# A change to a kernel

A Trainium2 kernel in raw Bass. Each change is traced through the code before it is run; then its result is given, and at the end why.

## The inputs

From the reference program:

~~~python
D_MODEL = 2048
BATCH = 1
SEQ = 256
DEPTH = 2
DEC_BATCH = 8
DEC_SEQ = 1
PAST_LEN = 2048
PAGE_SIZE = 128
N_A_LAYERS = DEPTH // 2
N_B_LAYERS = DEPTH - N_A_LAYERS
RMS_EPS = 1e-6
D_POOL = D_MODEL
POOL_WINDOWS = (2, 4, 8, 16)
N_POOL_GROUPS = len(POOL_WINDOWS)
POOL_GROUP_DIM = D_POOL // N_POOL_GROUPS
POOL_STATE = max(POOL_WINDOWS) - 1
HEAD_DIM = 128
DIL_PATTERNS = ((128, 1), (512, 4), (2048, 16))
N_DIL_GROUPS = len(DIL_PATTERNS)
HEADS_PER_GROUP = D_MODEL // 256
N_KV_HEADS = HEADS_PER_GROUP // 2
KV_DIM = N_KV_HEADS * HEAD_DIM
DIL_BLOCK = 128
MAX_WINDOW = max(w for w, _ in DIL_PATTERNS)
N_MEM = 256
MEM_HEADS = 4
MEM_HEAD_DIM = 128
MEM_DIM = MEM_HEADS * MEM_HEAD_DIM
D_FF = -(-8 * D_MODEL // (3 * 256)) * 256
kernel_name = 'yoco_pool_dilated_mem_decoder_step'
~~~

The reference program's inputs, by name, type and shape:

~~~text
x_prompt: float32 [1, 256, 2048]
x_sample: float32 [8, 1, 2048]
mem_prompt: float32 [1, 256, 2048]
state_pool: float32 [1, 8, 15, 2048]
cache_win_k: float32 [8, 2048, 4, 128]
cache_win_v: float32 [8, 2048, 4, 128]
cache_mem_k: float32 [2, 8, 256, 4, 128]
cache_mem_v: float32 [2, 8, 256, 4, 128]
norm_mix: float32 [2, 2048]
norm_mem_q: float32 [2, 2048]
norm_mem_kv: float32 [2, 2048]
norm_ffn: float32 [2, 2048]
pool_w_in: float32 [1, 2048, 2048]
pool_w_group: float32 [1, 4, 512, 512]
pool_scale: float32 [1, 2048]
pool_w_out: float32 [1, 2048, 2048]
norm_kv: float32 [2048]
w_k_shared: float32 [2048, 512]
w_v_shared: float32 [2048, 512]
dil_w_q: float32 [1, 2048, 3072]
dil_w_o: float32 [1, 1024, 2048]
mem_w_q: float32 [2, 2048, 512]
mem_w_k: float32 [2, 2048, 512]
mem_w_v: float32 [2, 2048, 512]
mem_w_o: float32 [2, 512, 2048]
ffn_w_gate: float32 [2, 2048, 5632]
ffn_w_up: float32 [2, 2048, 5632]
ffn_w_down: float32 [2, 5632, 2048]
norm_final: float32 [2048]
~~~

## The kernel

This version passes the check below. Parts that the changes do not touch are left out, as marked.

~~~python
from contextlib import ExitStack
import numpy as np
import concourse.bass as bass
from concourse import mybir
F32 = mybir.dt.float32
F32R = mybir.dt.float32r
ALU = mybir.AluOpType
ACT = mybir.ActivationFunctionType
AX = mybir.AxisListType
P = 128
D = 2048
DC = D // P
TP = 256
TS = 8
T = TP + TS
FF = 5632
FC = FF // P
MEMD = 512
NH_MEM = 4
KVH = 4
# ... lines 21 to 23 left out
PAST = 2048
WIN_KEYS = 128
NST = 15
# ... lines 27 to 30 left out
NSPLIT = 4
PARTS = (16, 16, 12)
GAIN = {"memkv": (0, 16), "mix": (32, 48), "memq": (64, 80), "ffn": (96, 112), "kv": (128,), "final": (144,),
        "scale": (160,)}
PHASES = [
    ("memload", 0, 4),
# ... lines 37 to 46 stand in the diff
    ("y", 0, 6),
]
N0, G0 = {}, {}
_n = _g = 0
for _name, _nb, _ni in PHASES:
    N0[_name], G0[_name] = _n, _g
# ... lines 53 to 55 left out
TURN0, _t = {}, 0
for _name, _nb, _ni in PHASES:
    if _nb == 0:
        TURN0[_name] = _t
        _t += _ni
CACHED = [(("mem", 0), 7), (("mem", 1), 8), (("x", 0), 4), (("x", 1), 1), (("x", 2), 3), (("state", 0), 2)]
for _l in range(2):
    CACHED += [((f"mk{_l}", i), s) for i, s in enumerate((9, 10, 5, 9))]
    CACHED += [((f"mv{_l}", i), s) for i, s in enumerate((0, 1, 2, 9))]
    if _l == 0:
        CACHED += [(("dk", b), (b - 1) % 5 if b else 6) for b in range(TS)]
        CACHED += [(("dv", b), (b + 7) % 5) for b in range(TS)]
# ... lines 68 to 71 left out
    CACHED_LAND[_k] = _c[_s]
H0 = {"p": 0, "z": 8, "m0": 16, "f0": 21, "dil": 43, "m1": 52, "f1": 57}
GEN = {"memkv0": 0, "mix0": 1, "memq0": 2, "ffn0": 3, "kv": 4, "mix1": 5, "memq1": 6, "ffn1": 7}
E0 = {"m0": 0, "dil": NH_MEM + 2, "m1": NH_MEM + 2 + NH + 2}
SC0 = {"m0": 0, "dil": TS, "m1": 2 * TS}
VU0 = {"m0": 0, "dil": TS, "m1": 2 * TS}
# ... lines 78 to 83 stand in the diff
    ctx = ExitStack()
    with ctx:
        def sb(name, shape, dt=F32):
            return ctx.enter_context(nc.sbuf_tensor(name, shape, dt))
        def sem(name):
            return ctx.enter_context(nc.semaphore(name))
# ... lines 90 to 103 left out
        att = sb("att", [P, 16 * T])
# ... lines 105 to 107 left out
        KT = kv_flat[:, 0:KVH * T].rearrange("p (h t) -> p h t", h=KVH)
        V = kv_flat[:, KVH * T:KVH * T + 2 * MEMD].rearrange("p (c k) -> p c k", c=2)
        mask = sb("mask", [P, NG, 2 * P])
        ident = sb("ident", [P, P])
        ones = sb("ones", [P, P])
        gains = sb("gains", [P, 176])
        R = sb("R", [P, T])
        Rc = sb("Rc", [P, 3])
# ... lines 116 to 118 left out
        tmp = sb("tmp", [P, 2360])
# ... lines 120 to 131 left out
        upF = tmp[:, 4 * T:6 * T].rearrange("p (m t) -> p m t", m=2)
        UP = TP + 16
        U, Ta, Tb = (tmp[:, i * 2 * UP:(i + 1) * 2 * UP].rearrange("p (m t) -> p m t", m=2) for i in range(3))
        wsum = tmp[:, 6 * UP:6 * UP + 128].rearrange("p (m b) -> p m b", m=DC)
        ut = tmp[:, 6 * UP + 128:6 * UP + 128 + DC * 23].rearrange("p (m t) -> p m t", m=DC)
        usm = tmp[:, 2200:2216].rearrange("p (m b) -> p m b", m=2)
        us2 = tmp[:, 2216:2232].rearrange("p (m b) -> p m b", m=2)
        invc = tmp[:, 2232:2296].rearrange("p (g t) -> p g t", g=4)
        stage = att[:, 0:1024]
        stage2 = att[:, 1024:2048]
        stage_m = tmp[:, 0:1024]
# ... lines 143 to 149 stand in the diff
        Pm = tmp[:, 0:1024].rearrange("p (a q j) -> p a q j", a=2, q=2)
        PTm = tmp[:, 1024:1536].rearrange("p (k t) -> p k t", k=2)
        PsD = tmp[:, 0:774].rearrange("p (b g j) -> p b g j", b=2, g=NG)
        PsDf = tmp[:, 0:774].rearrange("p (b j) -> p b j", b=2)
        PTzD = tmp[:, 776:1544].rearrange("p (g b k h) -> p g b k h", g=NG, b=TS, k=KVH)
        PTzM = tmp[:, 1808:2064].rearrange("p (k b h c) -> p k b h c", k=2, b=TS, h=NH_MEM)
        Os = tmp[:, 1552:1808].rearrange("p (b d) -> p b d", b=2)
        Vrep = tmp[:, 2064:2320].rearrange("p (b d) -> p b d", b=2)
# ... lines 158 to 163 stand in the diff
        ident_in, gains_in, mask_in = sem("ident_in"), sem("gains_in"), sem("mask_in")
        raw_in = [sem(f"raw_in{i}") for i in range(NSPLIT)]
        hi_ready, lo_ready = sem("hi_ready"), sem("lo_ready")
        half_used = sem("half_used")
        turned = sem("turned")
        acc_free = sem("acc_free")
        high_ready, low_ready = sem("high_ready"), sem("low_ready")
        xs_ready = sem("xs_ready")
        h_ready = sem("h_ready")
        ssq_ready, stat_ready, std_ready = sem("ssq_ready"), sem("stat_ready"), sem("std_ready")
        silu_ready = sem("silu_ready")
        zeros_ready = sem("zeros_ready")
        s_ready, s_free = sem("s_ready"), sem("s_free")
        nb_ready, e_ready, p_ready = sem("nb_ready"), sem("e_ready"), sem("p_ready")
        t_ready, pt_ready = sem("t_ready"), sem("pt_ready")
        o_ready, os_ready = sem("o_ready"), sem("os_ready")
        scored = sem("scored")
        kt_ready, kt_free = sem("kt_ready"), sem("kt_free")
        qz_ready = sem("qz_ready")
        v_used = sem("v_used")
        cached_in = [sem(f"cached_in{i}") for i in range(11)]
        y_ready = sem("y_ready")
        y_out = [sem("y_out0"), sem("y_out1")]
        rms_ready = sem("rms_ready")
# ... lines 188 to 193 stand in the diff
            seen = {}
            def following(eng, which):
                seen[which.name] = seen.get(which.name, 0) + 1
                eng.wait_ge(which, seen[which.name])
            return following
        def kcols(w, k0, nk, c0, nco):
            return w[k0 * P:(k0 + nk) * P, c0:c0 + nco].rearrange("(k p) c -> p k c", p=P)
        def pair_block(w, j, i):
            return kcols(w, 8 * i, 8, 256 * j, 256)
        def quad_block(w, i, k0=0):
            return kcols(w, k0, 4, 512 * i, 512)
        def weight_source(n):
# ... lines 206 to 209 left out
            if name[:4] == "memv":
                return kcols(a["mem_w_v"][int(name[4])], 4 * i, 4, 0, 512)
            if name == "win":
                return pair_block(a["pool_w_in"][0], i // 2, i % 2)
            if name == "grp":
                return a["pool_w_group"][0, i].rearrange("(k p) c -> p k c", p=P)
            if name == "wout":
                return pair_block(a["pool_w_out"][0], i // 2, i % 2)
            if name[:2] == "mq":
                return pair_block(a["mem_w_q"][int(name[2])], i // 2, i % 2)
            if name[:2] == "mo":
                return quad_block(a["mem_w_o"][int(name[2])], i)
# ... lines 222 to 228 stand in the diff
            if name == "do":
                return kcols(a["dil_w_o"][0], 0, 8, 256 * i, 256)
            layer, kind, part = int(name[1]), name[2], int(name[3])
            f0 = sum(PARTS[:part])
            if kind == "g":
                w = a["ffn_w_gate"] if i % 4 < 2 else a["ffn_w_up"]
                return kcols(w[layer], 8 * (i % 2), 8, (f0 + 2 * (i // 4)) * P, 256)
            if part < 2:
                return kcols(a["ffn_w_down"][layer], f0 + 8 * (i % 2), 8, 256 * (i // 2), 256)
            return kcols(a["ffn_w_down"][layer], f0 + 4 * (i % 3), 4, 512 * (i // 3), 512)
# ... lines 239 to 256 left out
        def load_cached(eng, key):
# ... lines 258 to 266 left out
            elif kind == "x":
                eng.dma_start(cached(key)[0:TS, :], a["x_sample"][:, 0, :]).then_inc(done, 16)
            elif kind == "state":
                eng.dma_start(cached(key)[0:TS * NST, :], a["state_pool"][0].rearrange("b t c -> (b t) c")).then_inc(done, 16)
# ... lines 271 to 274 left out
            else:
                src = a["cache_win_k" if kind == "dk" else "cache_win_v"][i].rearrange("t h d -> t (h d)")
                for g, d in enumerate(DILS):
                    rows = src[PAST - WIN_KEYS * d:PAST, :].rearrange("(p q) c -> p q c", q=d)[:, 0, :]
                    eng.dma_start(cached(key, g), rows).then_inc(done, 16)
        def cached_landed(eng, key):
            eng.wait_ge(cached_in[CACHED_SLOT[key]], CACHED_LAND[key])
        def landed(eng, n, more=0):
            eng.wait_ge(raw_in[n % NSPLIT], more * 4 + 16 * (n // NSPLIT + 1))
        xg = xs_flat[:, 0:DC * T].rearrange("p (m t) -> p m t", m=DC)
        def output_item(k):
            c, j = divmod(k, 2)
            rows, dst = (P, raw[:, c, :]) if c < 2 else (TS, att[0:TS, 0:D])
            g = G0["y"] + k
            banks = ab if c == 1 else acc
# ... lines 290 to 293 left out
        def _(eng):
            def load_block(n):
# ... lines 296 to 298 left out
                eng.dma_start(raw_as(n % NSPLIT, src.shape[1]), src).then_inc(raw_in[n % NSPLIT], 16)
            def loop_blocks(name, turns, per, source):
                with eng.Fori(0, turns) as i:
                    for j in range(per):
# ... lines 303 to 305 left out
                        eng.dma_start(raw_as(n % NSPLIT, src.shape[1]), src).then_inc(raw_in[n % NSPLIT], 16)
# ... lines 307 to 315 left out
            eng.dma_start(ident[:, :], a["c_ident"]).then_inc(ident_in, 16)
# ... lines 317 to 347 left out
        def _(eng):
# ... lines 349 to 353 left out
            def upto(n):
                while at[0] <= min(n, NBLOCKS - 1):
                    hi(at[0])
                    at[0] += 1
            def root(k, width=T, cols=0):
                eng.wait_ge(stat_ready, k)
                if width:
                    last = nc.scalar.activation(std[:, 0:width], ab[:, 3, 0:width], ACT.Sqrt, bias=eps[:, :], scale=1.0 / D)
                if cols:
                    last = nc.scalar.activation(stdc[:, 0:2], ab[:, 3, 300:302], ACT.Sqrt, bias=eps[:, :], scale=1.0 / D)
                if cols == 3:
                    last = nc.scalar.activation(stdc[0:TS, 2:3], ab[0:TS, 3, 302:303], ACT.Sqrt, bias=eps[0:TS, :],
                                                scale=1.0 / D)
                last.then_inc(std_ready, 1)
            def softmax_exp(parts):
                following(eng, nb_ready)
                for out, in_, b, d in parts:
# ... lines 371 to 376 stand in the diff
            def memory_keys_turned(l, b):
                eng.wait_ge(kt_ready, KT0[f"m{l}"] + b + 1)
                src = ab[:, 0:2, :] if b < 4 else acc[:, 2 * (G0[f"mq{l}"] % 2):2 * (G0[f"mq{l}"] % 2) + 2, :]
                nc.scalar.copy(KTm(b).rearrange("p h j -> p (h j)"), src.rearrange("p b c -> p (b c)")).then_inc(kt_free, 1)
            def memory_queries(l):
# ... lines 382 to 385 left out
                root(STAT[f"memq{l}"])
# ... lines 387 to 411 left out
            def ffn(l):
                for part in range(3):
                    n, g, turns = N0[f"f{l}g{part}"], G0[f"f{l}g{part}"], PARTS[part] // 2
                    def turn(i):
# ... lines 416 to 420 left out
                        eng.wait_ge(acc_free, 2 * i + (g + 1))
# ... lines 422 to 440 left out
            eng.wait_ge(acc_free, G0["xload"] + 1)
# ... lines 442 to 453 left out
            for gi in range(4):
                upto(N0["grp"] + gi + 2)
                for j in range(2):
                    g = G0["grp"] + 2 * gi + j
                    eng.wait_ge(half_used, 2 * (N0["grp"] + gi) + 1 + j)
                    eng.wait_ge(h_ready, 8 + (2 * gi - 1 + j if gi else 0))
                    eng.wait_ge(acc_free, g)
                    for m in range(2):
                        c = GAIN["scale"][0] + 4 * gi + 2 * j + m
                        last = nc.scalar.activation(zF[:, j, m, :], acc[:, 2 * (g % 2) + m, 0:T], ACT.Copy, scale=gains[:, c:c + 1])
                    last.then_inc(acc_free, 1)
            memory_queries(0)
# ... lines 466 to 482 stand in the diff
            def dil_keys(b):
                if b == 2:
                    eng.wait_ge(s_ready, NH_MEM + NH)
                if b >= 4:
                    eng.wait_ge(scored, SC0["dil"] + b - 3)
                nc.scalar.copy(KTb(b)[:, :, P].rearrange("p (g k) -> p g k", g=NG),
                               KT[:, :, TP + b].rearrange("p (o k) -> p o k", o=1).to_broadcast([P, NG, KVH]))
                for part in range(2):
                    g = gk + 2 * b + part
                    eng.wait_ge(turned, TURN0["dk"] + 2 * b + part + 1)
# ... lines 493 to 514 left out
            for k in range(1, 6, 2):
                eng.wait_ge(turned, TURN0["y"] + k + 1)
                if k == 1:
                    eng.wait_ge(rms_ready, 1)
                rows, dst, src, r = output_item(k)
                nc.scalar.activation(dst, src, ACT.Copy, scale=r).then_inc(y_out[1], 1)
        @block.tensor
        def _(eng):
# ... lines 523 to 527 left out
            def item_free(g, more=0):
                if g >= 2:
                    eng.wait_ge(acc_free, more + (g - 1))
# ... lines 531 to 536 left out
            def xtile(k, width=T):
                return xs[:, k, 0, 0:width], xs[:, k, 1, 0:width]
            def htile(k, width=T):
                h, k = (hA, k) if k < 8 else (hB, k - 8)
                return h[:, k, 0, 0:width], h[:, k, 1, 0:width]
            def xs_wait(gen):
                return lambda k: eng.wait_ge(xs_ready, 16 * GEN[gen] + k + 1)
            def h_wait(base):
                return lambda k: eng.wait_ge(h_ready, base + k // 2 + 1) if k % 2 == 0 else None
            def pair_item(n, g, nb, tile, ready=None, nmore=0, gmore=0, width=T, after_first=None, halves=None):
                item_free(g, gmore)
                for i in range(nb):
                    block_ready(n + i, nmore)
                    for k in range(8):
                        if ready is not None:
                            ready(8 * i + k)
                        for m in range(2):
                            last = products(acc[:, 2 * (g % 2) + m, 0:width], (n + i) % NSPLIT, k * 256 + m * P,
                                            tile(8 * i + k, width), i == k == 0, i == nb - 1 and k == 7)
                        if k % 4 == 3:
                            last.then_inc(half_used, 1)
                            if halves is not None and 2 * i + k // 4 in halves:
                                halves[2 * i + k // 4]()
                    if i == 0 and after_first is not None:
                        after_first()
            def pair_phase(name, items, nb, tile, ready=None, width=T, after_first=None):
                for j in range(items):
                    pair_item(N0[name] + nb * j, G0[name] + j, nb, tile, ready if j == 0 else None, width=width,
                              after_first=after_first if j == 0 else None)
# ... lines 566 to 583 left out
            def value_phase(name, samples, tile=None):
                n, g = N0[name], G0[name]
                item_free(g)
                if samples:
                    item_free(g + 1)
                for i in range(4):
                    block_ready(n + i)
                    s = (n + i) % NSPLIT
                    for c in range(3 if samples else 2):
                        out, t0, tn = (acc[:, 2 * (g % 2) + c, :], c * P, P) if c < 2 else (acc[0:TS, 2 * ((g + 1) % 2), :], TP, TS)
                        for k in range(4):
                            x_hi, x_lo = (part[:, t0:t0 + tn] for part in (tile or xtile)(4 * i + k))
                            w_hi, w_lo = whi[:, s, k * 512:(k + 1) * 512], wlo[:, s, k * 512:(k + 1) * 512]
                            mm(out, x_hi, w_hi, start=i == k == 0, stop=False)
                            mm(out, x_hi, w_lo, start=False, stop=False)
# ... lines 599 to 604 stand in the diff
                    last = nc.tensor.transpose(acc[0:rows, 2 * (g % 2) + j // 4, (j % 4) * P:(j % 4) * P + n],
                                               src, ident[0:src.shape[0], 0:src.shape[0]])
                last.then_inc(turned, 1)
            def statistics(k, width=T, cols=0):
                eng.wait_ge(ssq_ready, k)
                for m in range(2 if width else 0):
                    last = mm(ab[:, 3, 0:width], ones[:, :], ssq[:, m, 0:width], start=m == 0, stop=m == 1)
                for c in range(cols):
                    tn = P if c < 2 else TS
                    for m in range(2):
                        last = mm(ab[0:tn, 3, 300 + c:301 + c], ssq[:, m, c * P:c * P + tn], ones[:, 0:1],
                                  start=m == 0, stop=m == 1)
                last.then_inc(stat_ready, 1)
            def mem_attention(l):
# ... lines 619 to 621 left out
                def scores(h):
                    eng.wait_ge(acc_free, g + h // 2 + 1)
# ... lines 624 to 646 left out
                def turn_keys(b):
                    key = (f"mk{l}", b // 2)
                    cached_landed(eng, key)
                    if b == 4:
                        eng.wait_ge(acc_free, g + 1)
                    elif b:
                        eng.wait_ge(kt_free, k0 + b)
                    rows = cached(key).rearrange("p (b k c) -> p b k c", b=2, k=2)
# ... lines 655 to 660 left out
                def sample_scores(q):
                    eng.wait_ge(qz_ready, l + 1)
                    eng.wait_ge(kt_free, k0 + TS)
# ... lines 664 to 675 left out
                def sample_values(q, between=None):
# ... lines 677 to 679 left out
                    for k in range(2):
                        for h in range(NH_MEM):
                            for b in range(4 * q, 4 * q + 4):
                                rows = cached((f"mv{l}", b // 2)).rearrange("p (b k c) -> p b k c", b=2, k=2)
# ... lines 684 to 690 left out
                def turn_outputs(q):
                    following(eng, os_ready)
                    nc.tensor.transpose(ab[:, q, TP:TP + P], Os[:, q, :], ident[:, :]).then_inc(t_ready, 1)
                pair_item(n, g, 2, xtile, xs_wait(f"memq{l}"), after_first=lambda: statistics(STAT[f"memq{l}"]),
                          halves={b: lambda b=b: turn_keys(b) for b in range(4)})
                pair_item(n + 2, g + 1, 2, xtile,
                          halves={0: lambda: (scores(0), scores(1)), 1: lambda: turn_keys(4),
# ... lines 698 to 710 left out
                weigh(3)
                sample_values(0)
                turn_samples(1)
                sample_values(1, lambda: turn_outputs(0))
                turn_outputs(1)
            hd = H0["dil"]
# ... lines 717 to 723 stand in the diff
                       start=True, stop=True)
                for g in range(NG):
                    last = mm(ab[:, 2, g * P:(g + 1) * P], qd[:, a_, g, hh, 0:P], KT[:, kv, 0:P], start=True, stop=True)
                last.then_inc(s_ready, 1)
            def dil_turn(h):
                following(eng, p_ready)
                if h:
                    eng.wait_ge(h_ready, hd + h)
                for j, c in enumerate((TP, 0, P)):
                    last = nc.tensor.transpose(ab[:, 3, j * P:(j + 1) * P], Pn[:, c:c + P], ident[:, :])
                last.then_inc(t_ready, 1)
            def dil_out(h):
# ... lines 736 to 738 left out
                mm(ab[:, 3, P:TP], V[:, 1, v], PT[:, TP:TP + P], start=False, stop=True).then_inc(o_ready, 1)
# ... lines 740 to 745 left out
            def dil_sample_scores(q):
                eng.wait_ge(acc_free, gk + 8 * q + 8)
# ... lines 748 to 779 left out
            def dil_turn_outputs(q):
                following(eng, os_ready)
                nc.tensor.transpose(acc[:, q, 0:P], Os[:, q, :], ident[:, :]).then_inc(t_ready, 1)
# ... lines 783 to 814 left out
            pair_item(N0["memk0"], G0["memk0"], 2, xtile, xs_wait("memkv0"), width=TP)
            statistics(STAT["mem"], TP, 2)
            pair_item(N0["memk0"] + 2, G0["memk0"] + 1, 2, xtile, width=TP)
            def memory_keys_out(l):
                eng.wait_ge(acc_free, G0[f"memk{l}"] + 2)
# ... lines 820 to 823 left out
            pair_phase("memk1", 2, 2, htile, lambda k: eng.wait_ge(low_ready, k // 2 + 1), TP)
            for c in range(3):
                cached_landed(eng, ("x", c))
                rows = cached(("x", c))
# ... lines 828 to 831 left out
                else:
                    item_free(G0["xt"] + 4)
                    for m in range(DC):
                        last = nc.tensor.transpose(acc[:, 2 * ((G0["xt"] + 4) % 2), TS * m:TS * (m + 1)],
                                                   rows[0:TS, m * P:(m + 1) * P], ident[0:TS, 0:TS])
                    last.then_inc(turned, 1)
            cached_landed(eng, ("state", 0))
            for j in range(2):
                turn_item(G0["st"] + j, [(P, m, TS * NST, cached(("state", 0))[0:TS * NST, (8 * j + m) * P:(8 * j + m + 1) * P])
                                         for m in range(8)])
            value_phase("memv1", False, htile)
            memory_keys_out(1)
# ... lines 844 to 852 stand in the diff
                    turns = PARTS[part] // 2
                    if part == 0:
                        pair_item(N0[g_], G0[g_], 2, xtile, xs_wait(f"ffn{l}"), after_first=lambda: statistics(STAT[f"ffn{l}"]))
                        pair_item(N0[g_] + 2, G0[g_] + 1, 2, xtile)
                        with eng.Fori(1, turns) as i:
                            for j in range(2):
                                pair_item(N0[g_] + 2 * j, G0[g_] + j, 2, xtile, nmore=4 * i, gmore=2 * i)
                    else:
                        pair_loop(g_, turns, 2, xtile)
                    base = H0[f"f{l}"] + sum(PARTS[:part]) // 2
                    if part < 2:
                        pair_loop(d_, 4, 2, htile, h_wait(base))
                    else:
                        for q in range(4):
                            quad_item(N0[d_] + 3 * q, G0[d_] + 2 * q, 3, htile, h_wait(base) if q == 0 else None)
            def mem_layer(l):
                mem_attention(l)
                eng.wait_ge(h_ready, H0[f"m{l}"] + 5)
                for i in range(4):
# ... lines 872 to 889 stand in the diff
            eng.wait_ge(h_ready, hd + NH + 1)
            pair_phase("do", 8, 1, htile)
            mem_layer(1)
            for k in range(6):
                c, j = divmod(k, 2)
                g = G0["y"] + k
                eng.wait_ge(y_ready, 4 * j + 4)
                if k == 3:
                    statistics(STAT["final"], 0, 3)
                if k < 2:
                    item_free(g)
                elif k == 3:
                    eng.wait_ge(std_ready, STAT["final"])
                elif k > 3:
                    eng.wait_ge(y_out[k % 2], 1)
                rows, t0 = (P, c * P) if c < 2 else (TS, TP)
# ... lines 906 to 908 left out
                last.then_inc(turned, 1)
        @block.vector
        def _(eng):
# ... lines 912 to 918 left out
            def upto(n):
                while at[0] <= min(n, NBLOCKS - 1):
                    lo(at[0])
                    at[0] += 1
            def block_used(n, more=0, half=2):
                eng.wait_ge(half_used, more * 2 + (2 * n + half))
            def banks(g, width=T):
                return acc[:, 2 * (g % 2):2 * (g % 2) + 2, 0:width]
            def columns(g):
                return acc[:, 2 * (g % 2):2 * (g % 2) + 2, :].rearrange("p b (s c) -> p (b s) c", c=P)
            def twice(ap):
                return ap.rearrange("p (o t) -> p o t", o=1).to_broadcast([P, 2, ap.shape[1]])
            def rms(k, width=T, cols=0, signal=None):
                eng.wait_ge(std_ready, k)
                if width:
                    v.reciprocal(R[:, 0:width], std[:, 0:width])
                if cols:
                    v.reciprocal(Rc[:, 0:2], stdc[:, 0:2])
                if cols == 3:
                    last = v.reciprocal(Rc[0:TS, 2:3], stdc[0:TS, 2:3])
                    if signal is not None:
                        last.then_inc(signal, 1)
                eng.drain()
            def split_x(gain, m0, width=T):
# ... lines 943 to 947 left out
                for m in (m0, m0 + 1):
                    v.scalar_tensor_tensor(out=dst(m, 1), in0=x[:, m, 0:width], scalar=gains[:, gain + m:gain + m + 1],
                                           in1=dst(m, 0).bitcast(F32), op0=ALU.mult, op1=ALU.subtract).then_inc(xs_ready, 1)
            def add_x(g, m0, gain=None):
                dst = x[:, m0:m0 + 2, :]
                v.tensor_tensor(dst, banks(g), dst, ALU.add).then_inc(acc_free, 1)
# ... lines 954 to 965 left out
            def stage_item(g, k, rows, width=2 * 512):
                dst = (stage_u, stage2, stage_m, stage_u)[k]
                flat = acc[0:rows, 2 * (g % 2):2 * (g % 2) + 2, :].rearrange("p b c -> p (b c)")
                v.tensor_copy(dst[0:rows, 0:width], flat[:, 0:width]).then_inc(acc_free, 1)
            v.memset(ones[:, :], 1.0)
            v.memset(eps[:, :], EPS)
            v.memset(ab[:, :, :], 0.0).then_inc(zeros_ready, 1)
            for c in range(2):
                for j in range(2):
                    eng.wait_ge(turned, TURN0["memload"] + 2 * c + j + 1)
                    v.tensor_copy(x[:, 8 * j:8 * j + 8, c * P:(c + 1) * P], columns(G0["memload"] + 2 * c + j)).then_inc(acc_free, 1)
            eng.wait_ge(turned, TURN0["xload"] + 1)
            v.tensor_copy(gains[:, :], acc[:, 2 * (G0["xload"] % 2), 0:176]).then_inc(acc_free, 1)
# ... lines 979 to 985 left out
            def memory_keys(l, ahead):
                for j in range(2):
                    block_used(N0[f"memk{l}"] + 2 * j + 1)
                    g = G0[f"memk{l}"] + j
                    v.tensor_tensor(mKT[:, l, 2 * j:2 * j + 2, :], banks(g, TP), twice(R[:, 0:TP]), ALU.mult).then_inc(acc_free, 1)
                    upto(ahead + 2 * j if l == 0 else ahead + 1)
            def memory_values(l):
# ... lines 993 to 996 left out
                last.then_inc(acc_free, 1)
                eng.wait_ge(turned, TURN0[f"memkt{l}"] + 1)
# ... lines 999 to 1004 left out
            for c in range(3):
                for j in range(2 if c < 2 else 1):
                    g = G0["xt"] + 2 * c + j
                    eng.wait_ge(turned, TURN0["xt"] + 2 * c + j + 1)
                    if c < 2:
                        v.tensor_copy(x[:, 8 * j:8 * j + 8, c * P:(c + 1) * P], columns(g)).then_inc(acc_free, 1)
                    else:
                        v.tensor_copy(x[:, :, TP:T], acc[:, 2 * (g % 2), 0:P].rearrange("p (m b) -> p m b", b=TS)).then_inc(acc_free, 1)
            upto(N0["memv1"] + 2)
            for j in range(2):
                g = G0["st"] + j
                eng.wait_ge(turned, TURN0["st"] + j + 1)
                for q in range(2):
                    w = 2 << (2 * j + q)
                    rows = columns(g)[:, 4 * q:4 * q + 4, 0:TS * NST].rearrange("p s (b t) -> p s b t", t=NST)
                    last = v.tensor_reduce(wsum[:, 8 * j + 4 * q:8 * j + 4 * q + 4, :], rows[:, :, :, NST - (w - 1):NST],
                                           AX.X, ALU.add)
                last.then_inc(acc_free, 1)
# ... lines 1023 to 1030 left out
            for j in range(8):
# ... lines 1032 to 1040 left out
                gi = j // 2
# ... lines 1042 to 1044 left out
                v.tensor_tensor(usm, b[:, :, TP:T], twice(R[:, TP:T]), ALU.mult).then_inc(acc_free, 1)
# ... lines 1046 to 1049 left out
                for i in range(gi + 1):
                    dst, first = (Ta, Tb)[i % 2], 2 * step - 1
# ... lines 1052 to 1065 left out
            for gi in range(4):
                upto(N0["grp"] + gi + 2)
                for j in range(2):
                    block_used(N0["grp"] + gi)
                    eng.wait_ge(acc_free, G0["grp"] + 2 * gi + j + 1)
                    h, t = (hA, 4 * gi + 2 * j) if gi < 2 else (hB, 4 * gi + 2 * j - 8)
                    split_h(h, slice(t, t + 2), zF[:, j])
# ... lines 1073 to 1080 stand in the diff
                block_used(n + 1)
                add_x(G0["wout"] + j, 2 * j, GAIN["memq"][0])
            def maxima(parts):
                for in_, c, ax in parts:
                    v.tensor_reduce(small[:, c + 8:c + 9], in_, ax, ALU.max)
                eng.drain()
                for i, (_, c, _) in enumerate(parts):
                    last = v.tensor_scalar(small[:, c:c + 1], small[:, c + 8:c + 9], -SCALE, None, ALU.mult)
                    if i == len(parts) - 1:
# ... lines 1090 to 1105 left out
            def mem_attention(l):
# ... lines 1107 to 1109 left out
                def queries(j):
                    block_used(n + 2 * j + 1)
                    v.tensor_tensor(qm[:, 2 * j:2 * j + 2, :], banks(g + j), twice(R[:, :]), ALU.mult).then_inc(acc_free, 1)
# ... lines 1113 to 1121 left out
                def head_turned():
                    following(eng, t_ready)
                    v.tensor_copy(PTm[:, :, :].rearrange("p k t -> p (k t)"), ab[:, 2, :]).then_inc(pt_ready, 1)
# ... lines 1125 to 1130 left out
                def samples_probabilities(q):
                    inverses(16 + q, 1)
                    v.tensor_scalar(PsM[:, q, :], PsM[:, q, :], small[:, 28 + q:29 + q], None, ALU.mult).then_inc(p_ready, 1)
# ... lines 1134 to 1140 left out
                def samples_rows(q):
                    eng.wait_ge(v_used, VU0[f"m{l}"] + 4 * q + 4)
                    v.tensor_copy(Os[:, q, :], acc[:, 2 * ((g + 1) % 2) + q, 0:P]).then_inc(os_ready, 1)
# ... lines 1144 to 1185 left out
                samples_out(ab[:, 1, TP:TP + P], NH_MEM, 1).then_inc(h_ready, 1)
# ... lines 1187 to 1194 left out
            def ffn(l, gain):
                for part in range(3):
                    n, g, turns = N0[f"f{l}g{part}"], G0[f"f{l}g{part}"], PARTS[part] // 2
                    e0 = 22 * l + sum(PARTS[:part]) // 2
                    def turn(i, h, t):
                        first = part == 0 and isinstance(i, int)
# ... lines 1201 to 1205 left out
                        v.tensor_tensor(gateF, banks(g), twice(R[:, :]), ALU.mult).then_inc(acc_free, 1)
# ... lines 1207 to 1212 left out
                        v.tensor_tensor(upF, banks(g + 1), siluF, ALU.mult).then_inc(acc_free, 1)
# ... lines 1214 to 1217 left out
                    first = 0
                    if part == 0:
                        turn(0, hA, slice(0, 2))
                        first = 1
# ... lines 1222 to 1225 left out
                    if part < 2:
                        nd, gd = N0[f"f{l}d{part}"], G0[f"f{l}d{part}"]
                        with eng.Fori(0, 4) as i:
                            for j in range(2):
# ... lines 1230 to 1233 left out
                                v.tensor_tensor(dst, banks(gd + j), dst, ALU.add).then_inc(acc_free, 1)
                        eng.drain()
                        at[0] = nd + 18
                    else:
                        at[0] = n + 4 * turns + 2
                        nd = N0[f"f{l}d2"]
                        for q in range(4):
                            upto(nd + 3 * q + 4)
                            for j in range(2):
                                block_used(nd + 3 * q + 2, half=1 + j)
                                add_x(G0[f"f{l}d2"] + 2 * q + j, 4 * q + 2 * j, gain)
            mem_layer(0)
            ffn(0, GAIN["kv"][0])
            n = N0["ksh"]
# ... lines 1248 to 1270 stand in the diff
                following(eng, s_ready)
                S1 = S[:, 0:768].rearrange("p (g j) -> p g j", g=NG)
                S0 = S[:, 768:1152].rearrange("p (g j) -> p g j", g=NG)
                v.tensor_tensor(S1, ab[:, 0:2, :].rearrange("p b (g j) -> p (b g) j", j=TP)[:, 0:NG, :], mask[:, :, :], ALU.add)
                v.tensor_tensor(S0, ab[:, 2, 0:384].rearrange("p (g j) -> p g j", g=NG), mask[:, :, P:2 * P], ALU.add).then_inc(s_free, 1)
# ... lines 1276 to 1288 left out
            def dil_turned():
                following(eng, t_ready)
                v.tensor_copy(PT[:, :], ab[:, 3, 0:384]).then_inc(pt_ready, 1)
# ... lines 1292 to 1296 left out
            for hp in range(4):
                for j in range(6):
                    n, g = N0["dq"] + 6 * hp + j, G0["dq"] + 3 * hp + j // 2
                    upto(n + 2)
                    if j % 2:
                        block_used(n)
                        dst = qd[:, hp % 2, j // 2]
                        v.tensor_tensor(dst, banks(g), twice(R[:, :]), ALU.mult).then_inc(acc_free, 1)
# ... lines 1305 to 1311 left out
            def dil_samples_probabilities(q):
                inverses(16 + q, 1)
                v.tensor_scalar(PsDf[:, q, :], PsDf[:, q, :], small[:, 28 + q:29 + q], None, ALU.mult).then_inc(p_ready, 1)
# ... lines 1315 to 1323 left out
            def dil_samples_rows(q):
                eng.wait_ge(v_used, VU0["dil"] + 4 * q + 4)
                v.scalar_tensor_tensor(out=Os[:, q, :], in0=Vrep[:, q, :], scalar=small[:, 8 + q:9 + q],
                                       in1=ab[:, (3, 0)[q], 0:P], op0=ALU.mult, op1=ALU.add).then_inc(os_ready, 1)
# ... lines 1328 to 1342 left out
            eng.wait_ge(vrep_in, 16 * TS)
# ... lines 1344 to 1351 left out
            samples_out(acc[:, 1, 0:P], NH, 1).then_inc(h_ready, 1)
# ... lines 1353 to 1361 left out
            for k in range(0, 6, 2):
                eng.wait_ge(turned, TURN0["y"] + k + 1)
                rows, dst, src, r = output_item(k)
                v.tensor_scalar(dst, src, r, None, ALU.mult).then_inc(y_out[0], 1)
        @block.gpsimd
        def _(eng):
# ... lines 1368 to 1379 left out
            def taken(g):
                eng.wait_ge(acc_free, g + 1)
            def by_item(g):
                return lambda j: taken(g + j)
            def load_memory_rows(l):
# ... lines 1385 to 1391 left out
                eng.wait_ge(kt_ready, KT0[f"m{l}"] + TS)
# ... lines 1393 to 1418 left out
            squares(lambda j: taken(G0["xt"] + 4))
            eng.dma_start(mem_v_p[0, 0].rearrange("(c p) h d -> p c (h d)", p=P), mV[:, 0, :, :]).then_inc(out_done, 16)
            eng.dma_start(mem_k_p[0, 0].rearrange("(c p) h d -> p c (h d)", p=P),
                          stage_u.rearrange("p (c k) -> p c k", c=2)).then_inc(stored[0], 16)
            taken(G0["memkt1"])
            eng.dma_start(mem_v_p[1, 0].rearrange("(c p) h d -> p c (h d)", p=P), mV[:, 1, :, :]).then_inc(out_done, 16)
# ... lines 1425 to 1431 stand in the diff
            eng.dma_start(pool_s[0, :, 0:NST - 1, :], a["state_pool"][0, :, 1:NST, :]).then_inc(out_done, 16)
            load_first_keys(0)
            squares(by_item(G0["wout"]))
# ... lines 1435 to 1448 stand in the diff
                r = 32 * (b % 4)
                dst = Vrep[r:r + NH, b // 4, :]
                src = v_s[b, 0].rearrange("k (o d) -> k o d", o=1).to_broadcast([KVH, 2, P])
                eng.dma_start(dst, src).then_inc(vrep_in, 16)
            eng.wait_ge(half_used, 2 * N0["do"])
            for i, (key, _) in enumerate(later):
                if i >= 5:
                    kind, b = later[i - 5][0]
                    if kind == "dk":
                        eng.wait_ge(turned, TURN0["dk"] + 2 * (b + 1))
# ... lines 1459 to 1466 left out
            eng.wait_ge(out_done, 16 * 4)
            eng.wait_ge(stored[0], STORED[4])
            eng.wait_ge(stored[1], STORED[5])
            eng.wait_ge(vs_done, 16)
# ... lines 1471 to 1498 left out
~~~

## The check

Each version is built for the chip and then run in the instruction-level simulator with its race detector on. The run must end, and the outputs must be finite and agree with the reference within bounds. A version can fail by a data race, a semaphore race, a deadlock, NaN or inf, wrong values, a read of memory that it has not written, or a refusal by the build. The simulator fills memory that was never written with NaN and refuses most reads of bytes that still belong to an earlier tile.

## Change 1, to the kernel above

~~~diff
--- before.py
+++ after.py
@@ -37,10 +37,10 @@
     ("xload", 0, 1),
     ("memk0", 4, 2), ("memv0", 4, 1), ("memkt0", 0, 1),
     ("memk1", 4, 2), ("xt", 0, 5), ("st", 0, 2), ("memv1", 4, 1), ("memkt1", 0, 1),
-    ("win", 16, 8), ("grp", 4, 8), ("ut", 0, 2), ("wout", 16, 8),
+    ("win", 16, 8), ("grp", 4, 8), ("wout", 16, 8),
     ("mq0", 4, 2), ("mo0", 4, 8),
     ("f0g0", 32, 16), ("f0d0", 16, 8), ("f0g1", 32, 16), ("f0d1", 16, 8), ("f0g2", 24, 12), ("f0d2", 12, 8),
-    ("ksh", 4, 2), ("vsh", 4, 2), ("kt", 0, 2),
+    ("ksh", 4, 2), ("vsh", 4, 2),
     ("dq", 24, 12), ("dk", 0, 16), ("do", 8, 8),
     ("mq1", 4, 2), ("mo1", 4, 8),
     ("f1g0", 32, 16), ("f1d0", 16, 8), ("f1g1", 32, 16), ("f1d1", 16, 8), ("f1g2", 24, 12), ("f1d2", 12, 8),
@@ -78,6 +78,7 @@
 KT0 = {"m0": 0, "m1": TS}
 STORED = [16, 16, 48, 48, 64, 64]
 GAINS_IN = 16 * 7
+SIDE = {"ut": 0, "kt": 2, "vt": 4}
 STAT = {"mem": 1, "mix0": 2, "memq0": 3, "ffn0": 4, "kv": 5, "memq1": 6, "ffn1": 7, "final": 8}
 def trunk(nc, a, o):
     (y_p, y_s, pool_p, pool_s, wk_p, wv_p, k_s, v_s, mem_k_p, mem_v_p) = o
@@ -143,7 +144,7 @@
         stage_u = kv_flat[:, 0:1024]
         zF = tmp[:, 0:4 * T].rearrange("p (j m t) -> p j m t", j=2, m=2)
         gain_rows = att[:, 2048:2304]
-        Vsm = att[0:TS, 2304:2816]
+        VT = att[:, 2048:2048 + 4 * T].rearrange("p (h t) -> p h t", h=KVH)
         S = tmp[:, 0:1152]
         Pn = tmp[:, 1152:1536]
         PT = tmp[:, 1536:1920]
@@ -158,6 +159,7 @@
         std = sb("std", [P, T])
         stdc = sb("stdc", [P, 3])
         sq = sb("sq", [P, 2, T])
+        Vsm = sq[0:TS, :, :].rearrange("p m t -> p (m t)")[:, 0:MEMD]
         PsM = sq[:, :, 0:TP]
         acc = ctx.enter_context(nc.psum_tensor("acc", [P, 4, 512], F32))
         ab = ctx.enter_context(nc.psum_tensor("ab", [P, 4, 512], F32))
@@ -188,6 +190,7 @@
         y_stored = sem("y_stored")
         stored = [sem("stored0"), sem("stored1")]
         out_done = sem("out_done")
+        side_turned, side_free = sem("side_turned"), sem("side_free")
         vs_done = sem("vs_done")
         vrep_in = sem("vrep_in")
         def counter():
@@ -222,7 +225,7 @@
             if name == "ksh":
                 return pair_block(a["w_k_shared"], i // 2, i % 2)
             if name == "vsh":
-                return kcols(a["w_v_shared"], 4 * i, 4, 0, 512)
+                return pair_block(a["w_v_shared"], i // 2, i % 2)
             if name == "dq":
                 hp, g = divmod(i // 2, NG)
                 return kcols(a["dil_w_q"][0], 8 * (i % 2), 8, (g * NH + 2 * hp) * P, 256)
@@ -371,6 +374,10 @@
                     last = nc.scalar.activation(out, in_, ACT.Exp, bias=small[:, b:b + 1], scale=SCALE,
                                                 accum_out=small[:, d:d + 1])
                 last.then_inc(e_ready, 1)
+            def side_copy(k, out):
+                eng.wait_ge(side_turned, k + 1)
+                rows, width = out.shape
+                nc.scalar.copy(out, ab[0:rows, 0:2, :].rearrange("p b c -> p (b c)")[:, 0:width]).then_inc(side_free, 1)
             def copy_item(g, out, in_):
                 eng.wait_ge(acc_free, g)
                 nc.scalar.copy(out, in_).then_inc(acc_free, 1)
@@ -466,17 +473,18 @@
             mem_attention(0)
             ffn(0)
             upto(N0["ksh"] + 2)
-            root(STAT["kv"], T, 3)
+            root(STAT["kv"])
+            upto(N0["vsh"] + 3)
+            side_copy(SIDE["kt"], stage)
+            side_copy(SIDE["kt"] + 1, stage2[0:TS, 0:MEMD])
             upto(N0["dq"] + 1)
-            for j, (rows, width) in enumerate(((P, 1024), (TS, 512))):
-                g = G0["kt"] + j
-                eng.wait_ge(turned, TURN0["kt"] + j + 1)
-                copy_item(g, (stage, stage2)[j][0:rows, 0:width],
-                          acc[0:rows, 2 * (g % 2):2 * (g % 2) + 2, :].rearrange("p b c -> p (b c)")[:, 0:width])
             dil = [(S[:, 0:768], S[:, 0:768], 0, 4), (S[:, 768:1152], S[:, 768:1152], 1, 5)]
             for hp in range(4):
                 for j in range(6):
                     upto(N0["dq"] + 6 * hp + j + 2)
+                    if hp == 0 and j == 1:
+                        side_copy(SIDE["vt"], V.rearrange("p c k -> p (c k)"))
+                        side_copy(SIDE["vt"] + 1, Vsm)
                     if hp and j in (0, 2):
                         softmax_exp(dil)
             gk = G0["dk"]
@@ -599,6 +607,13 @@
                             last = mm(out, x_lo, w_hi, start=False, stop=i == 3 and k == 3)
                         if c == 0 or c == (2 if samples else 1):
                             last.then_inc(half_used, 1)
+            def side_turn(k, parts):
+                if k:
+                    eng.wait_ge(side_free, k)
+                for rows, j, n, src in parts:
+                    last = nc.tensor.transpose(ab[0:rows, j // 4, (j % 4) * P:(j % 4) * P + n],
+                                               src, ident[0:src.shape[0], 0:src.shape[0]])
+                last.then_inc(side_turned, 1)
             def turn_item(g, parts):
                 item_free(g)
                 for rows, j, n, src in parts:
@@ -717,7 +732,9 @@
             def dil_scores(h):
                 a_, hh, kv = (h // 2) % 2, h % 2, h // 2
                 eng.wait_ge(acc_free, G0["dq"] + 3 * (h // 2) + 3)
-                if h:
+                if h == 0:
+                    eng.wait_ge(side_free, SIDE["vt"] + 2)
+                else:
                     eng.wait_ge(s_free, h)
                 for g in range(NG):
                     mm(ab[:, g // 2, (g % 2) * TP:(g % 2 + 1) * TP], qd[:, a_, g, hh, P:TP], KT[:, kv, 0:TP],
@@ -844,9 +861,12 @@
             pair_phase("win", 8, 2, xtile, xs_wait("mix0"), after_first=lambda: statistics(STAT["mix0"]))
             for gi in range(4):
                 quad_item(N0["grp"] + gi, G0["grp"] + 2 * gi, 1, lambda k, gi=gi: htile(4 * gi + k), h_wait(2 * gi))
-            for j in range(2):
-                turn_item(G0["ut"] + j, [(23, m, P, ut[:, 8 * j + m, :]) for m in range(8)])
-            pair_phase("wout", 8, 2, htile, h_wait(H0["z"]))
+            def new_rows(j):
+                return [(23, m, P, ut[:, 8 * j + m, :]) for m in range(8)]
+            for j in range(8):
+                pair_item(N0["wout"] + 2 * j, G0["wout"] + j, 2, htile, h_wait(H0["z"]) if j == 0 else None,
+                          halves={0: lambda: side_turn(SIDE["ut"], new_rows(0)), 1: lambda: side_turn(SIDE["ut"] + 1, new_rows(1))}
+                          if j == 0 else None)
             def ffn(l):
                 for part in range(3):
                     g_, d_ = f"f{l}g{part}", f"f{l}d{part}"
@@ -872,18 +892,24 @@
                     quad_item(N0[f"mo{l}"] + i, G0[f"mo{l}"] + 2 * i, 1, htile, None)
                 ffn(l)
             mem_layer(0)
-            pair_phase("ksh", 2, 2, xtile, xs_wait("kv"), after_first=lambda: statistics(STAT["kv"], T, 3))
-            value_phase("vsh", True)
-            eng.wait_ge(acc_free, G0["ksh"] + 2)
-            turn_item(G0["kt"], [(P, 4 * c + h, P, KT[:, h, c * P:(c + 1) * P]) for c in range(2) for h in range(KVH)])
-            turn_item(G0["kt"] + 1, [(TS, h, P, KT[:, h, TP:T]) for h in range(KVH)])
+            pair_phase("ksh", 2, 2, xtile, xs_wait("kv"), after_first=lambda: statistics(STAT["kv"]))
+            def turn_shared(k, of, g):
+                eng.wait_ge(acc_free, g + 2)
+                side_turn(SIDE[k], [(P, 4 * c + h, P, of[:, h, c * P:(c + 1) * P]) for c in range(2) for h in range(KVH)])
+            def turn_shared_samples(k, of):
+                side_turn(SIDE[k] + 1, [(TS, h, P, of[:, h, TP:T]) for h in range(KVH)])
+            keys = {0: lambda: turn_shared("kt", KT, G0["ksh"]), 1: lambda: turn_shared_samples("kt", KT)}
+            values = {0: lambda: turn_shared("vt", VT, G0["vsh"]), 2: lambda: turn_shared_samples("vt", VT)}
+            pair_item(N0["vsh"], G0["vsh"], 2, xtile)
+            pair_item(N0["vsh"] + 2, G0["vsh"] + 1, 2, xtile, halves=keys)
             steps = [lambda h: dil_scores(h), lambda h: dil_scores(h + 1), lambda h: dil_turn(h), lambda h: dil_out(h),
                      lambda h: dil_turn(h + 1), lambda h: dil_out(h + 1)]
             for hp in range(4):
                 for g in range(NG):
                     n, gi = N0["dq"] + 6 * hp + 2 * g, G0["dq"] + 3 * hp + g
                     first = (lambda hp=hp, g=g: steps[2 * g](2 * hp - 2)) if hp else None
-                    pair_item(n, gi, 2, xtile, xs_wait("mix1") if hp == g == 0 else None, after_first=first)
+                    pair_item(n, gi, 2, xtile, xs_wait("mix1") if hp == g == 0 else None, after_first=first,
+                              halves=values if hp == g == 0 else None)
                     if hp:
                         steps[2 * g + 1](2 * hp - 2)
             dil_last()
@@ -1073,8 +1099,9 @@
             eng.drain()
             eng.wait_ge(stored[0], STORED[0])
             for j in range(2):
-                eng.wait_ge(turned, TURN0["ut"] + j + 1)
-                stage_item(G0["ut"] + j, 2 + j, 23)
+                eng.wait_ge(side_turned, SIDE["ut"] + j + 1)
+                v.tensor_copy((stage_m, stage_u)[j][0:23, :],
+                              ab[0:23, 0:2, :].rearrange("p b c -> p (b c)")).then_inc(side_free, 1)
             for j in range(8):
                 n = N0["wout"] + 2 * j
                 upto(n + 3)
@@ -1248,23 +1275,20 @@
             for j in range(2):
                 upto(n + 2 * j + 2)
                 if j == 0:
-                    rms(STAT["kv"], T, 3)
+                    rms(STAT["kv"])
                 upto(n + 2 * j + 3)
                 block_used(n + 2 * j + 1)
                 v.tensor_tensor(KT[:, 2 * j:2 * j + 2, :], banks(G0["ksh"] + j), twice(R[:, :]), ALU.mult).then_inc(acc_free, 1)
             v.memset(Vrep, 0.0)
+            for j in range(2):
+                upto(N0["vsh"] + 2 * j + 3)
+                block_used(N0["vsh"] + 2 * j + 1)
+                v.tensor_tensor(VT[:, 2 * j:2 * j + 2, :], banks(G0["vsh"] + j), twice(R[:, :]), ALU.mult).then_inc(acc_free, 1)
             upto(N0["dq"] + 1)
-            block_used(N0["vsh"] + 3)
-            g = G0["vsh"]
-            for c in range(2):
-                last = v.tensor_scalar(V[:, c, :], acc[:, 2 * (g % 2) + c, :], Rc[:, c:c + 1], None, ALU.mult)
-            last.then_inc(acc_free, 1)
-            v.tensor_scalar(Vsm, acc[0:TS, 2 * ((g + 1) % 2), :], Rc[0:TS, 2:3], None, ALU.mult).then_inc(acc_free, 1)
             for m in range(0, DC, 2):
                 split_x(GAIN["mix"][1], m)
             eng.wait_ge(stored[0], STORED[4])
             eng.wait_ge(stored[1], STORED[5])
-            eng.wait_ge(vs_done, 16)
             v.memset(QzD, 0.0)
             eng.drain()
             def dil_max(h):
@@ -1425,7 +1449,7 @@
             eng.dma_start(mem_k_p[1, 0].rearrange("(c p) h d -> p c (h d)", p=P),
                           stage2.rearrange("p (c k) -> p c k", c=2)).then_inc(stored[1], 16)
             for j in range(2):
-                taken(G0["ut"] + j)
+                eng.wait_ge(side_free, SIDE["ut"] + j + 1)
                 src, cols = (stage_m, stage_u)[j], slice(1024 * j, 1024 * (j + 1))
                 eng.dma_start(pool_p[0, 0, :, cols], src[0:NST, :]).then_inc(stored[j], 16)
                 eng.dma_start(pool_s[0, :, NST - 1, cols], src[NST:NST + TS, :]).then_inc(stored[j], 16)
@@ -1435,14 +1459,15 @@
             load_memory_rows(0)
             squares(by_item(G0["mo0"]))
             squares(by_item(G0["f0d2"]))
-            taken(G0["vsh"] + 1)
-            eng.dma_start(v_s.rearrange("b t h d -> (b t) (h d)"), Vsm).then_inc(vs_done, 16)
-            eng.dma_start(wv_p[0].rearrange("(c p) h d -> p c (h d)", p=P), V[:, :, :]).then_inc(out_done, 16)
-            taken(G0["kt"])
+            eng.wait_ge(side_free, SIDE["kt"] + 1)
             eng.dma_start(wk_p[0].rearrange("(c p) h d -> p c (h d)", p=P),
                           stage.rearrange("p (c k) -> p c k", c=2)).then_inc(stored[0], 16)
-            taken(G0["kt"] + 1)
+            eng.wait_ge(side_free, SIDE["kt"] + 2)
             eng.dma_start(k_s.rearrange("b t h d -> (b t) (h d)"), stage2[0:TS, 0:MEMD]).then_inc(stored[1], 16)
+            eng.wait_ge(side_free, SIDE["vt"] + 1)
+            eng.dma_start(wv_p[0].rearrange("(c p) h d -> p c (h d)", p=P), V[:, :, :]).then_inc(out_done, 16)
+            eng.wait_ge(side_free, SIDE["vt"] + 2)
+            eng.dma_start(v_s.rearrange("b t h d -> (b t) (h d)"), Vsm).then_inc(vs_done, 16)
             load_cached(eng, ("dk", 0))
             eng.wait_ge(vs_done, 16)
             for b in range(TS):
~~~

### Trace

1. The hunks in order.
 - PHASES: "ut" and "kt" leave (two nb=0 items each); "vsh" stays at 4 blocks and 2 items.
 - SIDE indices: ut 0, kt 2, vt 4.
 - VT is new at att[2048:3104]. Vsm moves from att[2304:2816] to sq.
 - New semaphores side_turned and side_free.
 - The vsh weight blocks become pair_block.
 - ACT: side_copy is new; root("kv") loses its columns; there are four side copies.
 - PE: side_turn into ab banks 0 and 1; dil_scores(0) waits side_free 6; ut turns move into wout block 0; ksh, vsh and dq are rearranged.
 - DVE: ut copies come from ab; VT replaces V; the vs_done wait goes.
 - Pool: new waits, and the v_s and wv_p stores move behind the key stores.

2. Do the running numbers survive? TURN0, G0 and N0 are computed from PHASES. Two items leave at each place, so every later g keeps its parity and `2 * (g % 2)` keeps its banks. vsh had two acc_free increments and has two now. The removed ut increments were DVE's and the kt ones ACT's, and both the items and the increments are gone. Each vsh block still gives two half_used increments (k=3 and k=7). The last old grp item is now followed by wout, and DVE waited for `G0["grp"] + 2 * gi + j + 1` before its own wout increments, so the two writers of acc_free stay ordered. Counts agree.

3. ut: can DVE and PE block each other? DVE sits at `eng.wait_ge(side_turned, SIDE["ut"] + j + 1)` before its wout loop. PE issues side_turn(0) after k=3 of block wout+0 and side_turn(1) after k=7. That needs hi and lo of wout+0. The last grp trip has upto(N0["grp"]+5), which is wout+1, on both ACT and DVE. h_wait(8) asks for h_ready 9..12, and the eight splits of grp come earlier in DVE's stream. side_turn(1) waits side_free 1, which DVE's first copy gives. item_free(G0wout) needs acc_free G0wout-1, an older item. No cycle.

4. ut data: eight [P,23] sources give [23,128] outputs at bank m//4, column (m%4)*128. The DVE copy takes [23,1024] into stage_m (tmp 0:1024), then stage_u. ut occupies tmp 1760:2128, clear of stage_m. Pool waits side_free 1, then 2, before its stores. stored[0] runs 16, 48, 64 as in STORED, and stored[1] likewise.

5. After ut, does mem_attention(0) overwrite ab banks 0 and 1 under DVE's second copy? turn_keys(0) has no kt_free wait. PE has passed item_free for late wout and mq0 items, whose acc_free increments DVE issues after both copies. The Trainium skill states VectorE is strict FIFO and updates fire at completion, so the copies are done.

6. kt: PE enters vsh item 1 (block vsh+2). After k=3 it waits acc_free G0ksh+2, given once both halves of KT are written, and side_free 2 (already met). It raises side_turned to 3. After k=7 side_turn(3) waits side_free 3. ACT must reach side_copy(2): before it stands upto(vsh+3), whose hi reuses slot (vsh+3)%4 after block ksh+3, already used. ACT copies and side_free is 3; PE turns the samples, side_turned 4; ACT makes it 4. DVE's trip j=1 has upto(vsh+5), that is dq+1, needing ACT's hi(dq+1), which comes after both copies. PE needs from DVE only lo up to vsh+3, done in trip j=0. No cycle.

7. vt: DVE writes VT items 0 and 1 after block_used(vsh+1) and (vsh+3). PE in dq item 0, after block dq+0 k=3, waits acc_free G0vsh+2 and side_free 4, and raises side_turned to 5. ACT at hp=0, j=1 has done upto(dq+3), whose slot was last block vsh+3, used by then. It copies V, side_free 5. PE's half 2 comes after block dq+1 k=3; lo(dq+1) is in DVE's trip j=1. side_turned 6, ACT copies Vsm, side_free 6. dil_scores(0) waits 6 before writing banks 0 and 1, which also covers the V that dil_out reads. Closed.

8. side_free has two incrementing engines. Could a wait be met by the wrong one? DVE gives 1 and 2. ACT's third needs side_turned 3, which PE gives only after side_free 2. Ordered.

9. Values: pair_block gives output columns 256j, so VT[:,h,t] is dimension h*128+p of token t, scaled by R[t], the same factor Rc held. Turned to column (4c+h)*128, this is V[token, c, h*128+d]. Samples land as [8, 512], and side_copy slices 1024 to 512. All transposes are F32 from SBUF into PSUM, and ACT may read PSUM. Rc for "kv" has no remaining printed reader.

10. Vsm in sq: sq holds 2*264=528 columns and 512 are used. Was sq still in use? The kv squares precede ssq_ready, statistics, and ACT's root, so ACT's write is later. The v_s store waits side_free 6, and Pool itself waits vs_done before continuing to later squares. PsM of layer 1 comes after the dilated phase; its end needs Vrep, loaded after vs_done. Closed.

11. stage and stage2 are written by ACT earlier than before, but their last users belong to layer 0, which PE finished before ksh. The Pool stores wait side_free 3 and 4, and DVE holds stored[0] and stored[1] at 64 before going on.

12. VT's far edge: VT ends at att column 3104. The removed vs_done wait stood before `v.memset(QzD, 0.0)` and the qd writes. If qd lies in att as [2,3,2,264], half 0 is 0:1584, clear of VT. Half 1 is first written at hp=1 after block_used of dq+7, past both VT turns; the skill says matmuls complete in program order.

13. QzD is less covered: no DVE wait between the VT writes and its memset asks for side_turned 6. An overlap with 2048:3104 would race with PE's transposes. The lines that place QzD and qd are left out. The printed s_ready wait at b == 2 shows key buffers reusing qd after all heads, which fits qd in att with QzD behind column 3168, but does not prove it. No printed line shows an overlap.

14. Vrep: its memset precedes the VT writes in DVE's queue, and Pool's loads come after side_free 6 and vs_done. Output DMA counts on out_done and vs_done are unchanged.

15. Weighing: no cycle, miscount or layout error appears. The riskiest new access is VT in att, read by PE in dq item 0 while DVE moves on; block_used closes it for later qd writes, and only the unseen place of QzD remains open. Its stay in banks 0 and 1 is closed by `eng.wait_ge(side_free, SIDE["vt"] + 2)`. The forecast is a pass.

Verdict before the run: it passes the check (chance of passing: 75 in 100).

### Result

The version passed the check. It also gave the right result on a Trainium2 chip.

## Why change 1 passed

A near version failed with a data race:

~~~text
RaceCondition: Single-core race (core 0)
WRITE(tmp) without proper synchronization with prior op READ(tmp) that updates vs_done to 16, but this WRITE only waited on vs_done >= 0. The prior op is SDMA packets on SWDGE queue 0 (qPoolDynamic) engines 0,1,2,3,4,5,6,7 (#25 on engine 0).
Prior Instruction I-14925 :  PL DMACopy wait:S[side_free]>=6 out=[dt.float32@out_7_set:[[512, 8], [1, 512]]] in=[dt.float32@tmp_set+1552:[[2360, 8], [1, 512]]] queue=qPoolDynamic mode=Copy oob_is_err=True cce_op=AluOpType.bypass single_packet=False ant_dge_precooked=False  update:S[vs_done]+=16
[cut]
~~~

From that version to this one:

~~~diff
--- before.py
+++ after.py
@@ -157,8 +157,8 @@
         Os = tmp[:, 1552:1808].rearrange("p (b d) -> p b d", b=2)
         Vrep = tmp[:, 2064:2320].rearrange("p (b d) -> p b d", b=2)
-        Vsm = tmp[0:TS, 1552:2064]
         std = sb("std", [P, T])
         stdc = sb("stdc", [P, 3])
         sq = sb("sq", [P, 2, T])
+        Vsm = sq[0:TS, :, :].rearrange("p m t -> p (m t)")[:, 0:MEMD]
         PsM = sq[:, :, 0:TP]
         acc = ctx.enter_context(nc.psum_tensor("acc", [P, 4, 512], F32))
~~~

The place most easily broken is Vsm's lifetime. The v_s store reads Vsm asynchronously, and this change removes `eng.wait_ge(vs_done, 16)` from the DVE stream.

The near version kept Vsm in tmp[0:TS, 1552:2064]. Its message reports a WRITE(tmp) that waited on vs_done >= 0 against the DMA reading tmp_set+1552, 512 wide. The writer is not named. It is likely the first PT copy, `v.tensor_copy(PT[:, :], ab[:, 3, 0:384])`, since PT is tmp[:, 1536:1920] and needs no vs_done. The kernel before the change had Vsm in att and still had the DVE wait.

Here Vsm lies in sq, 512 of 528 columns, so PT and Os cannot touch it. ACT's side copy comes after `root(STAT["kv"])`, which follows the statistics made from the kv squares. The next printed user of sq is PsM in memory attention 1. Pool waits `eng.wait_ge(vs_done, 16)` before the Vrep loads, and DVE waits `eng.wait_ge(vrep_in, 16 * TS)` before finishing the dilated part, so that reuse is ordered.

The rule comes from the message and the Trainium skill's DMA page: a buffer is free for writing once the DMA's full completion count has been waited for, directly or through a chain.

The trace in hindsight. The forecast was right. Step 10 decided it: it finds Vsm's new place in sq and the chain from vs_done through Vrep to PsM. Steps 12 and 13 rest on left-out lines: where qd and QzD lie is assumed, and the b == 2 wait is only an inference. The race-checked run and the chip run raised no fault there, though the addresses stay unprinted. The trace did not set the removed vs_done wait against PT, the neighbour that makes the choice of sq matter.

To carry over. When a change removes a wait on a store's completion and moves the stored buffer, list every later writer of the new bytes and find for each the chain back to that store's full count.
